# Release waits of the expert-weight ring loads around the matrix that is staged partly outside the ring

A Trainium2 kernel in raw Bass, reviewed for correctness before it was run.

## The reference

~~~python
import math
import jax, jax.numpy as jnp
from jax import lax
import numpy as np
D_MODEL = 1024
BATCH = 1
SEQ = 256
DEPTH = 1
DEC_BATCH = 8
DEC_SEQ = 8
PAST_LEN = 2048
PAGE_SIZE = 128
D_MIX = D_MODEL
D_CONV = D_MIX // 2
D_HGRN = D_MIX - D_CONV
CONV_WIDTH = 3
CONV_GROUPS = 8
HGRN_EXPAND = 128
HGRN_HEADS = D_HGRN // HGRN_EXPAND
DK = HGRN_EXPAND
DV = D_HGRN // HGRN_HEADS
CHUNK = 64
N_EXPERTS = 32
TOP_K = 4
D_FF = D_MODEL
SWIGLU_LIMIT = 7.0
SWIGLU_ALPHA = 1.702
EPS = 1e-6
D_PROJ = 3 * D_CONV + 4 * D_HGRN
kernel_name = "hybrid_shortconv_hgrn2_moe_step"
def rmsnorm(x, w):
    xf = x.astype(jnp.float32)
    y = xf * lax.rsqrt(jnp.mean(xf * xf, axis=-1, keepdims=True) + EPS)
    return (y * w.astype(jnp.float32)).astype(x.dtype)
def short_conv(u, buf, conv_w, conv_b):
    L = u.shape[1]
    upad = jnp.concatenate([buf.astype(u.dtype), u], axis=1)
    out = (conv_w[0] * upad[:, 0:L] + conv_w[1] * upad[:, 1:L + 1]
           + conv_w[2] * upad[:, 2:L + 2] + conv_b)
    return out, upad[:, -(CONV_WIDTH - 1):]
def hgrn2_chunked(q, logf, k, v, s0):
    B, L, H, _ = q.shape
    c = math.gcd(CHUNK, L)
    n = L // c
    def blocks(a):
        return a.reshape(B, n, c, H, a.shape[-1]).transpose(1, 0, 2, 3, 4)
    mask = jnp.tril(jnp.ones((c, c), dtype=bool))[None, :, :, None, None]
    def step(S, inp):
        qc, lfc, kc, vc = inp
        A = jnp.cumsum(lfc, axis=1)
        inter = jnp.einsum('bthk,bhkv->bthv', qc * jnp.exp(A), S)
        diff = A[:, :, None] - A[:, None, :]
        decay = jnp.exp(jnp.where(mask, diff, -jnp.inf))
        scores = jnp.einsum('bthk,bshk,btshk->bths', qc, kc, decay)
        intra = jnp.einsum('bths,bshv->bthv', scores, vc)
        AL = A[:, -1]
        S_new = (jnp.exp(AL)[..., None] * S
                 + jnp.einsum('bshk,bshv->bhkv', kc * jnp.exp(AL[:, None] - A), vc))
        return S_new, inter + intra
    S_fin, o = lax.scan(step, s0, (blocks(q), blocks(logf), blocks(k), blocks(v)))
    o = o.transpose(1, 0, 2, 3, 4).reshape(B, L, H, DV)
    return o, S_fin
def moe(h, router_w, router_b, w_gate, b_gate, w_up, b_up, w_down, b_down):
    Bsz, L, D = h.shape
    t = h.reshape(Bsz * L, D)
    logits = (t @ router_w + router_b).astype(jnp.float32)
    vals, idx = lax.top_k(logits, TOP_K)
    gates = jax.nn.softmax(vals, axis=-1)
    combine = jnp.einsum('tk,tke->te', gates, jax.nn.one_hot(idx, N_EXPERTS, dtype=jnp.float32))
    y = jnp.zeros((Bsz * L, D), jnp.float32)
    for e in range(N_EXPERTS):
        a = jnp.minimum((t @ w_gate[e] + b_gate[e]).astype(jnp.float32), SWIGLU_LIMIT)
        u = jnp.clip((t @ w_up[e] + b_up[e]).astype(jnp.float32), -SWIGLU_LIMIT, SWIGLU_LIMIT)
        hid = ((u + 1.0) * a * jax.nn.sigmoid(SWIGLU_ALPHA * a)).astype(t.dtype)
        y = y + combine[:, e:e + 1] * (hid @ w_down[e] + b_down[e]).astype(jnp.float32)
    return y.astype(h.dtype).reshape(Bsz, L, D)
def layer(x, conv_state, hgrn_state, lb, norm_mix_w, w_in, conv_w, conv_b, gnorm_w, w_out,
          norm_ffn_w, router_w, router_b, w_gate, b_gate, w_up, b_up, w_down, b_down):
    B, L, _ = x.shape
    h = rmsnorm(x, norm_mix_w)
    proj = h @ w_in
    bg, cg, v_c, q, f, i, g = jnp.split(
        proj, np.cumsum([D_CONV, D_CONV, D_CONV, D_HGRN, D_HGRN, D_HGRN])[:].tolist(), axis=-1)
    conv_out, new_conv = short_conv(cg * v_c, conv_state, conv_w, conv_b)
    y_conv = bg * conv_out
    ff = f.astype(jnp.float32)
    lbf = lb.astype(jnp.float32)
    logf = jnp.log(lbf + (1.0 - lbf) * jax.nn.sigmoid(ff))
    k = (1.0 - lbf) * jax.nn.sigmoid(-ff)
    heads = lambda a: a.astype(jnp.float32).reshape(B, L, HGRN_HEADS, -1)
    o, new_hgrn = hgrn2_chunked(heads(q), heads(logf), heads(k), heads(i),
                                hgrn_state.astype(jnp.float32))
    o = o * lax.rsqrt(jnp.mean(o * o, axis=-1, keepdims=True) + EPS)
    o = o.reshape(B, L, D_HGRN) * gnorm_w.astype(jnp.float32) * jax.nn.silu(g.astype(jnp.float32))
    mix = jnp.concatenate([y_conv, o.astype(x.dtype)], axis=-1) @ w_out
    x = x + mix
    x = x + moe(rmsnorm(x, norm_ffn_w), router_w, router_b, w_gate, b_gate, w_up, b_up,
                w_down, b_down)
    return x, new_conv, new_hgrn
def setup_inputs(seed: int = 0) -> dict:
    key = jax.random.key(seed)
    ks = jax.random.split(key, 24)
    nrm = lambda k, s, sc: jax.random.normal(k, s, jnp.float32) * sc
    return {
        "x_prompt": nrm(ks[0], (BATCH, SEQ, D_MODEL), 1.0),
        "x_sample": nrm(ks[1], (DEC_BATCH, DEC_SEQ, D_MODEL), 1.0),
        "state_conv": nrm(ks[2], (DEPTH, DEC_BATCH, CONV_WIDTH - 1, D_CONV), 1.0),
        "state_hgrn": nrm(ks[3], (DEPTH, DEC_BATCH, HGRN_HEADS, DK, DV), 0.3),
        "lb_logits": nrm(ks[4], (DEPTH + 1, D_HGRN), 0.5),
        "norm_mix_w": 1.0 + nrm(ks[5], (DEPTH, D_MODEL), 0.02),
        "w_in": nrm(ks[6], (DEPTH, D_MODEL, D_PROJ), D_MODEL ** -0.5),
        "conv_w": nrm(ks[7], (DEPTH, CONV_WIDTH, D_CONV), CONV_WIDTH ** -0.5),
        "conv_b": nrm(ks[8], (DEPTH, D_CONV), 0.01),
        "gnorm_w": 1.0 + nrm(ks[9], (DEPTH, D_HGRN), 0.02),
        "w_out": nrm(ks[10], (DEPTH, D_MIX, D_MODEL), D_MIX ** -0.5),
        "norm_ffn_w": 1.0 + nrm(ks[11], (DEPTH, D_MODEL), 0.02),
        "router_w": nrm(ks[12], (DEPTH, D_MODEL, N_EXPERTS), D_MODEL ** -0.5),
        "router_b": nrm(ks[13], (DEPTH, N_EXPERTS), 0.01),
        "w_gate": nrm(ks[14], (DEPTH, N_EXPERTS, D_MODEL, D_FF), D_MODEL ** -0.5),
        "b_gate": nrm(ks[15], (DEPTH, N_EXPERTS, D_FF), 0.01),
        "w_up": nrm(ks[16], (DEPTH, N_EXPERTS, D_MODEL, D_FF), D_MODEL ** -0.5),
        "b_up": nrm(ks[17], (DEPTH, N_EXPERTS, D_FF), 0.01),
        "w_down": nrm(ks[18], (DEPTH, N_EXPERTS, D_FF, D_MODEL), D_FF ** -0.5),
        "b_down": nrm(ks[19], (DEPTH, N_EXPERTS, D_MODEL), 0.01),
        "final_norm_w": 1.0 + nrm(ks[20], (D_MODEL,), 0.02),
    }
def reference(x_prompt, x_sample, state_conv, state_hgrn, lb_logits, norm_mix_w, w_in, conv_w,
              conv_b, gnorm_w, w_out, norm_ffn_w, router_w, router_b, w_gate, b_gate, w_up,
              b_up, w_down, b_down, final_norm_w):
    lb_all = jnp.cumsum(jax.nn.softmax(lb_logits.astype(jnp.float32), axis=0), axis=0)
    xp, xs = x_prompt, x_sample
    conv_p, hgrn_p, conv_s, hgrn_s = [], [], [], []
    for l in range(DEPTH):
        w = (norm_mix_w[l], w_in[l], conv_w[l], conv_b[l], gnorm_w[l], w_out[l], norm_ffn_w[l],
             router_w[l], router_b[l], w_gate[l], b_gate[l], w_up[l], b_up[l], w_down[l],
             b_down[l])
        zc = jnp.zeros((BATCH, CONV_WIDTH - 1, D_CONV), x_prompt.dtype)
        zh = jnp.zeros((BATCH, HGRN_HEADS, DK, DV), jnp.float32)
        xp, cp, hp = layer(xp, zc, zh, lb_all[l], *w)
        xs, cs, hs = layer(xs, state_conv[l], state_hgrn[l], lb_all[l], *w)
        conv_p.append(cp)
        hgrn_p.append(hp.astype(x_prompt.dtype))
        conv_s.append(cs.astype(state_conv.dtype))
        hgrn_s.append(hs.astype(state_hgrn.dtype))
    y_prompt = rmsnorm(xp, final_norm_w)
    y_sample = rmsnorm(xs, final_norm_w)
    return (y_prompt, y_sample, jnp.stack(conv_p), jnp.stack(hgrn_p), jnp.stack(conv_s),
            jnp.stack(hgrn_s))
_drawn_inputs = setup_inputs
def setup_inputs(seed=0):
    import zlib
    import numpy as np
    out = dict(_drawn_inputs(seed))
    spreads = {}
    factors = {'b_gate': 8.0, 'b_up': 22.028, 'b_down': 8.0, 'final_norm_w': 8.622}
    for name, (base, spread) in spreads.items():
        noise = np.random.default_rng([zlib.crc32(name.encode()), seed]).standard_normal(out[name].shape)
        drawn = base * np.exp(spread * noise) if base else spread * noise
        out[name] = __import__('jax').numpy.asarray(drawn.astype(out[name].dtype))
    for name, factor in factors.items():
        out[name] = (out[name] * factor).astype(out[name].dtype)
    return out
~~~

## The kernel before

This version failed with a data race:

~~~text
RaceCondition: Single-core race (core 0)
WRITE(ring) without proper synchronization with prior op READ(ring) which is PE instruction #749, but this WRITE is only synchronized with PE instructions through #748. The current op is SDMA packets on HWDGE queue of SP (qSPDynamicHW) engines 0,1,2,3,4,5,6,7,8,9,10,11,12,13,14,15 (#54 on engine 0).
Prior Instruction I-3502 :  PE Matmult wait:S[late_in2]>=R[PE_tmp_3280] out=[dt.float32@ps_set+512:[[4096, 64], [1, 512]]] in=[dt.float32@ring_set+18432:[[32768, 128], [8, 128], [1, 4]], dt.float32@R3_set+2624:[[4608, 128], [1, 64]]] start_tensor_calc=False stop_tensor_calc=False tile_size=(128, 64) tile_position=(0, 0) 
Current Instruction I-143 :  SP DMACopy wait:S[w_used]>=19 out=[dt.float32@ring_set+16384:[[32768, 128], [1, 4096]]] in=[dt.float32@in_w_down_set+2097152:[[8192, 128], [1, 4096]]] queue=qSPDynamicHW mode=Copy oob_is_err=True cce_op=AluOpType.bypass single_packet=False ant_dge_precooked=True  update:S[ring_in8]+=16
~~~

Parts that the change does not touch are left out, as marked.

~~~python
import concourse.bass as bass
from concourse import mybir
from contextlib import ExitStack
def hybrid_shortconv_hgrn2_moe_step(nc, A):
    f32, bf16, u8 = mybir.dt.float32, mybir.dt.bfloat16, mybir.dt.uint8
    i32, u32 = mybir.dt.int32, mybir.dt.uint32
    ALU, ACT, AX = mybir.AluOpType, mybir.ActivationFunctionType, mybir.AxisListType
    D = 1024
    KT = D // 128
    NP, NSEQ, LS = 256, 8, 8
    NT = NP + NSEQ * LS
    TOK = [(0, 128), (128, 128), (256, 64)]
    NH = 4
    E = 32
    SLOTS = 64
    ROUNDS = NT // SLOTS
    HALF = D // 2
    WIDE = [D, D, HALF]
    TOPK = 4
    LIMIT, ALPHA, EPS = 7.0, 1.702, 1e-6
    NLEV = 7
    NR = 16
    W_CHUNK = {"f": (2, 8), "q": (4, 6), "i": (6, 10), "g": (8, 12), "cg": (10, 2), "vc": (12, 4), "bg": (14, 0)}
    L_S0, L_BIAS, L_WOUT, L_EXP = 0, 18, 20, 24
    LPE = 12
    PER_BODY = 4
    BODIES = E // PER_BODY
    MPB = 3 * PER_BODY
    FINE = 2
    FIRST = 4
    WOUT_MATRIX = 3
# ... lines 32 to 34 left out
    UNITS = ([("f", h) for h in range(NH)] + [("q", h) for h in range(NH)]
             + [("i", c, b) for c in range(2) for b in range(2)] + [("i", 0, 2)] + [("g", h) for h in range(NH)]
             + [("cg", c) for c in range(NH)] + [("vc", c) for c in range(NH)] + [("bg", c) for c in range(NH)])
    UIDX = {u: n for n, u in enumerate(UNITS)}
    UNITS_OF = [(len(UNITS) + 1) // 2, len(UNITS) // 2]
    STEPS = ([("lev", l, p) for l in range(NLEV + 1) for p in range(2)] + [("pause",), ("cross",)] + [("o", h) for h in range(NH)]
             + [("ss", h) for h in range(NH)] + [("ktok",), ("pause",), ("stp",)] + [("sts", p) for p in range(2)])
    STEPS[10:10] = [("s0q", p) for p in range(2)]
    SCHED = []
# ... lines 44 to 50 left out
    LGB = [5, 0, 1]
    LAST = [0, 6, 3]
# ... lines 53 to 57 left out
    with ctx:
        def sb(name, shape, dt=f32):
            return ctx.enter_context(nc.sbuf_tensor(name, shape, dt))
        def sem(name):
            return ctx.enter_context(nc.semaphore(name))
# ... lines 63 to 89 left out
        sc = view(R3, 1280, "p (h t) -> p h t", shape=(4, 448), h=4)
        busy = R3[:, 1280:1600].bitcast(bf16)
        v = view(R3, 3072, "p (b d) -> p b d", shape=(3, 512), b=3)
        xs = [view(R1, 2560, shape=(D,)), view(R1, 3584, shape=(D,)), view(R2, 0, shape=(HALF,))]
        histRows = view(R3, 3072, shape=(512,))
        maskIn = view(R3, 3584, "p (l t) -> p l t", shape=(NLEV, 128), l=NLEV)
        h2f = view(R3, 0, "p (b d) -> p b d", shape=(2, D), b=2)
        kTok = view(R3, 1280, "p (n d) -> p n d", shape=(10, 128), n=10)
        stP = view(R3, 0, "p (h d) -> p h d", shape=(4, 128), h=4)
        tailT = view(R3, 4096, shape=(512,))
        x2T = view(R3, 3072, "p (k t) -> p k t", shape=(8, 128), k=8)
        ga, gs, gu, gt, xgs, xgT, hidT, yrest, hid = [view(R3, 512 * n, shape=(512,)) for n in range(9)]
        ysb = R1[:, 4608:5120].bitcast(bf16).rearrange("p (s d) -> p s d", s=2)
        ysb = [ysb[:, 0, :], ysb[:, 1, :], R4[:, 2240:2496].bitcast(bf16)]
        cv = view(R4, 0, "p (c t) -> p c t", shape=(4, NT), c=4)
        u = view(R4, 1280, "p (c t) -> p c t", shape=(4, NT + 2 + 2 * NSEQ), c=4)
        junk = view(R4, 0, shape=(D,))
        bias3 = R4[:, 0:1536].bitcast(bf16).rearrange("p (m d) -> p m d", m=3)
        oh = view(R4, 1536, "p (b k e) -> p b k e", shape=(3, TOPK, E), b=3, k=TOPK)
        PT = R4[:, 1920:1920 + NT].bitcast(bf16).rearrange("p (n t) -> p n t", n=2)
        consts = sb("consts", [128, 128 * 4 + 34 + 8 + 8 + 32])
        ident, tri, ones, iota2 = [consts[:, 128 * n:128 * n + 128] for n in range(4)]
        expCol = consts[:, 512:546]
        roundStart = consts[:, 546:554]
        seqMask = consts[:, 554:562]
        expId = consts[:, 562:594]
        levMask = sb("levMask", [128, NLEV, 128], u8)
        fold = sb("fold", [128, 64])
        halfIota = sb("halfIota", [128, 4 * SLOTS])
        levMaskS = sc[:, 3, 384:432].bitcast(u8).rearrange("p (l t) -> p l t", l=3)
        trib = sb("trib", [128, 128], bf16)
        onesb = sb("onesb", [128, 128], bf16)
        identb = sb("identb", [128, 128], bf16)
        gates = sb("gates", [128, 2, 3])
        rw = sb("rw", [128, 8, E])
        rb = sb("rb", [128, E])
        parRows = sb("parRows", [52, 128])
        par = sb("par", [128, 52])
        lbW = sb("lbW", [128, 5, 4])
        lb = sb("lb", [128, 4])
        oml = sb("oml", [128, 4])
        epsT = sb("epsT", [128, 1])
        tail = sb("tail", [128, 4, 18])
        st = sb("st", [128, 24])
        f8 = sb("f8", [128, 4, NSEQ])
        lg = sb("lg", [128, 3, E])
        mx = sb("mx", [128, 3, 8])
        mi = sb("mi", [128, 3, 8], u32)
        ex = sb("ex", [128, 3, 4])
        comb = sb("comb", [128, 3, E + 1])
        sel = sb("sel", [128, 3, E], bf16)
        posm = sb("posm", [128, 3, E + 1])
        cmax = sb("cmax", [128, 1])
        roundsT = sb("rounds", [128, 1], i32)
        P = sb("P", [128, 4, 2 * SLOTS], bf16)
        eh = sb("eh", [128, 2, SLOTS], bf16)
        ps = ctx.enter_context(nc.psum_tensor("ps", [128, 8, 512], f32))
        ringIn = [sem(f"ring_in{s}") for s in range(NR)]
        lateIn = [sem(f"late_in{g}") for g in range(4)]
        endIn = sem("end_in")
        earlyIn, woutUsed = sem("early_in"), sem("wout_used")
        startIn = [sem(f"start_in{n}") for n in range(2)]
        xIn = [sem(f"x_in{b}") for b in range(3)]
        constIn, maskInSem, parIn, routerIn, histIn = sem("const_in"), sem("mask_in"), sem("par_in"), sem("router_in"), sem("hist_in")
        s0In, biasIn, fnwIn = sem("s0_in"), sem("bias_in"), sem("fnw_in")
        s0Out, stOut, tailOut, yOut = sem("s0_out"), sem("state_out"), sem("tail_out"), sem("y_out")
        parMM, histMM, xTMM, projMM, levMM, oMM = sem("par_mm"), sem("hist_mm"), sem("xT_mm"), sem("proj_mm"), sem("lev_mm"), sem("o_mm")
        s0qMM, s0qOut = sem("s0q_mm"), sem("s0q_out")
        ssMM, kTokMM, stPMM, stSMM, tailMM = sem("ss_mm"), sem("ktok_mm"), sem("stp_mm"), sem("sts_mm"), sem("tail_mm")
        woutMM, x2TMM, lgMM, posMM = sem("wout_mm"), sem("x2T_mm"), sem("lg_mm"), sem("pos_mm")
        wUsed = sem("w_used")
        xgMM, gtMM, xgTMM, hidTMM, scatMM = sem("xg_mm"), sem("gt_mm"), sem("xgT_mm"), sem("hidT_mm"), sem("scat_mm")
        unitOut = [sem(f"unit_out{n}") for n in range(2)]
        ssqDone, rootDone, expDone = sem("ssq_done"), sem("root_done"), sem("lbexp_done")
        gSig, crossOut, oSq, oRoot = sem("gsig"), sem("cross_out"), sem("osq"), sem("oroot")
        kTokOut, tailTOut = sem("ktok_out"), sem("tailT_out")
        ssq2Done, root2Done, x2TOut, exDone, partDone = (sem("ssq2"), sem("root2"), sem("x2T_out"), sem("ex_done"),
                                                          sem("part_done"))
        sigDone, xgOut, gtOut, hidTOut = sem("sig_done"), sem("xg_out"), sem("gt_out"), sem("hidT_out")
        finSq, finRoot = sem("fin_sq"), sem("fin_root")
        step = sem("dve_step")
        parOut, scaleDone, hTOut, levOut, kScaled = sem("par_out"), sem("scale_done"), sem("hT_out"), sem("lev_out"), sem("k_scaled")
        f8Out, mixDone, stPOut, stSOut = sem("f8_out"), sem("mix_done"), sem("stp_out"), sem("sts_out")
        x2Done, resid, mxDone, selDone, posOut = (sem("x2_done"), sem("resid"), sem("mx_done"),
                                                         sem("sel_done"), sem("pos_out"))
        h2Parts, roundsDone, histOut, epsOut, maskOut = (sem("h2_parts"), sem("rounds_done"), sem("hist_out"), sem("eps_out"),
                                                         sem("mask_out"))
        prep, gatesDone, aDone, uDone, tDone = sem("prep"), sem("gates_done"), sem("a_done"), sem("u_done"), sem("t_done")
        hidDone, xgTOut, accDone = sem("hid_done"), sem("xgT_out"), sem("acc_done")
        posShift, zeroed, moeDone, finDone, normed = sem("pos_shift"), sem("zeroed"), sem("moe_done"), sem("fin_done"), sem("normed")
        lastMM = sem("last_mm")
        yHigh, yRest, yMid, yLow = sem("y_high"), sem("y_rest"), sem("y_mid"), sem("y_low")
        aloneP, aloneV, aloneT = sem("alone_pool"), sem("alone_dve"), sem("alone_pe")
        warm = sem("warm")
        busyOut = sem("busy_out")
        identIn, foldOut, foldMM, finFoldMM, earlyP = sem("ident_in"), sem("fold_out"), sem("fold_mm"), sem("fin_fold_mm"), sem("early_p")
        rwOut, fnwMM = sem("rw_out"), sem("fnw_mm")
        vSelDone, s0Scaled, tailIn, biasDone, biasPart, biasRest, ehDone = (sem("vsel_done"), sem("s0_scaled"), sem("tail_in"),
                                                                  sem("bias_done"), sem("bias_part"), sem("bias_rest"), sem("eh_done"))
        w_in = A["w_in"][0].rearrange("(k p) n -> p k n", p=128)
        w_out = A["w_out"][0].rearrange("(k p) n -> p k n", p=128)
        w_exp = [A[n][0].rearrange("e (p j) n -> e p (j n)", j=8) for n in ("w_gate", "w_up", "w_down")]
        b_exp = [A[n][0] for n in ("b_gate", "b_up", "b_down")]
        s0 = ring[:, L_S0:L_S0 + 2, :].rearrange("p s (n d) -> p (s n) d", d=128)
        s0v = s0.rearrange("p (b h) d -> p b h d", h=NH)
        biasRaw = ring[:, L_BIAS % NR:L_BIAS % NR + 2, :].rearrange("p s n -> p (s n)")
        def slot_k(L, cols):
            return ring[:, L % NR, :].rearrange("p (k n) -> p k n", n=cols)
        def later_blocks(ap, l):
            lead = " ".join("abc"[:len(ap.shape) - 1])
            v = ap.rearrange(f"{lead} (n two t) -> {lead} n two t", two=2, t=1 << (l - 1))
            return v[:, :, 1, :] if len(ap.shape) == 2 else v[:, :, :, 1, :]
        START = 1
        def bank(h):
            return 2 + 2 * (h % 2) + h // 2
        def credit(eng, *sems):
            for s in sems:
                eng.sem_inc(s, START)
        def count_of_rounds(eng):
            return eng.value_load(roundsT[0:1, :], min_val=1, max_val=ROUNDS)
        def further_rounds(eng, one_round, close_round=lambda r: None, rounds=None):
            rounds = count_of_rounds(eng) if rounds is None else rounds
            with eng.If(rounds > 1):
                close_round(0)
                with eng.Fori(1, ROUNDS) as r:
                    with eng.If(rounds > r):
                        one_round(r)
                        close_round(r)
                        eng.nop()
                    with eng.Else():
                        eng.nop()
                eng.nop()
            with eng.Else():
                eng.nop()
        block = ctx.enter_context(nc.Block())
        @block.sync
        def _(sp):
            def load_matrix(e, m, s):
                sp.dma_start(ring[:, s:s + 4, :].rearrange("p s n -> p (s n)"), w_exp[m][e]).then_inc(ringIn[s], 16)
            def load_half(e, m, s, half, arrived):
                at = 2 * half
                sp.dma_start(ring[:, s + at:s + at + 2, :].rearrange("p s n -> p (s n)"),
                             w_exp[m][e, :, 4 * D * half:4 * D * half + 4 * D]).then_inc(arrived, 16)
            def load_quarter(e, m, s, n, arrived, at=None):
                to = ring[:, s + (n if at is None else at), :]
                sp.dma_start(to, w_exp[m][e, :, 2 * D * n:2 * D * n + 2 * D]).then_inc(arrived, 16)
            def load_extra(e, m, arrived):
                sp.dma_start(extra, w_exp[m][e, :, 0:2 * D]).then_inc(arrived, 16)
            def load_rest(e, m, s, n0, n, arrived):
                sp.dma_start(ring[:, s + n0 - 1:s + n0 - 1 + n, :].rearrange("p s n -> p (s n)"),
                             w_exp[m][e, :, 2 * D * n0:2 * D * (n0 + n)]).then_inc(arrived, 16)
            def load_in(L, col):
                sp.dma_start(slot_k(L, 256), w_in[:, :, 256 * col:256 * col + 256]).then_inc(ringIn[L % NR], 16)
            for b, (t0, n) in enumerate(TOK[:2]):
                sp.dma_start(xb[b], A["x_prompt"][0, t0:t0 + n, :]).then_inc(xIn[b], 16)
            sp.dma_start(ident, A["consts"][:, 0:128]).then_inc(identIn, 16)
            xs_in = A["x_sample"].rearrange("s t d -> (s t) d")
            for half in range(2):
                sp.dma_start(xb[2][64 * half:64 * half + 64], xs_in[:, HALF * half:HALF * half + HALF]).then_inc(xIn[2], 16)
            sp.dma_start(consts[:, 128:], A["consts"][:, 128:]).then_inc(constIn, 16)
            sp.wait_ge(xIn[0], 16)
            for kind in ("f", "q", "i", "g"):
                for j in range(2):
                    load_in(W_CHUNK[kind][0] + j, W_CHUNK[kind][1] + j)
            sp.dma_start(s0, A["state_hgrn"][0].rearrange("b h k v -> k (b h) v")).then_inc(s0In, 16)
            for kind in ("cg", "vc", "bg"):
                for j in range(2):
                    load_in(W_CHUNK[kind][0] + j, W_CHUNK[kind][1] + j)
            sp.wait_ge(projMM, load_done(L_BIAS + 1 - NR))
            for m in range(3):
                for part in range(4):
                    sp.dma_start(biasRaw[32 * part:32 * part + 32, D * m:D * m + D], b_exp[m]).then_inc(biasIn, 16)
            for c in range(4):
                sp.wait_ge(projMM, load_done(L_WOUT + c - NR))
                sp.dma_start(slot_k(L_WOUT + c, D), w_out[:, 2 * c:2 * c + 2, :]).then_inc(ringIn[(L_WOUT + c) % NR], 16)
            for i in range(MPB):
                L = L_EXP + 4 * i
                s, e, m = L % NR, i // 3, i % 3
                if i == WOUT_MATRIX:
                    for n in range(4):
                        sp.wait_ge(*((woutUsed, n + 1) if n < 3 else (woutMM, 3)))
                        load_quarter(e, m, s, n, ringIn[s] if n == 3 else earlyIn)
                    sp.sem_inc(lateIn[s // 4], 16)
                elif i < 4:
                    for before in range(L - NR, L - NR + 4):
                        if before in (L_S0 + NR, L_S0 + NR + 1):
                            sp.wait_ge(s0Out, 16)
                        elif before in (L_BIAS, L_BIAS + 1):
                            sp.wait_ge(biasDone, 1)
                        else:
                            sp.wait_ge(projMM, load_done(before))
                    load_matrix(e, m, s)
                    sp.sem_inc(lateIn[s // 4], 16)
                elif i == FIRST:
                    sp.wait_ge(woutMM, 3)
                    load_extra(e, m, ringIn[s])
                    for n, arrived in enumerate((startIn[0], lateIn[s // 4], startIn[1])):
                        sp.wait_ge(wUsed, n + 1 + START)
                        load_quarter(e, m, s, n + 1, arrived, n)
                else:
                    sp.wait_ge(wUsed, 4 * (i - 4) + 2 + START)
                    load_half(e, m, s, 0, ringIn[s])
                    sp.wait_ge(wUsed, 4 * (i - 4) + 4 + START)
                    load_half(e, m, s, 1, lateIn[s // 4])
            sp.sem_inc(endIn, 16)
            def body(first, it, halves=False, ends=False):
                for i in range(MPB):
                    s, e, m = (L_EXP + 4 * i) % NR, it * PER_BODY + i // 3, i % 3
                    used = lambda n: (first + 4 * (i - 4) + n) + it * (LPE * PER_BODY) + START
                    if i == FIRST:
                        load_extra(e, m, ringIn[s])
                        if halves:
                            sp.wait_ge(wUsed, used(1))
                            load_rest(e, m, s, 1, 1, startIn[0])
                            sp.wait_ge(wUsed, used(3))
                            load_rest(e, m, s, 2, 2, lateIn[s // 4])
                        else:
                            sp.wait_ge(wUsed, used(3))
                            load_rest(e, m, s, 1, 3, startIn[0])
                            sp.sem_inc(lateIn[s // 4], 16)
                        sp.sem_inc(startIn[1], 16)
                    elif halves:
                        sp.wait_ge(wUsed, used(2))
                        load_half(e, m, s, 0, ringIn[s])
                        if ends and i == MPB - 1:
                            sp.wait_ge(wUsed, used(3))
                            load_quarter(e, m, s, 2, lateIn[s // 4])
                            sp.wait_ge(wUsed, used(4))
                            load_quarter(e, m, s, 3, endIn)
                        else:
                            sp.wait_ge(wUsed, used(4))
                            load_half(e, m, s, 1, lateIn[s // 4])
                    else:
                        sp.wait_ge(wUsed, used(4))
                        load_matrix(e, m, s)
                        sp.sem_inc(lateIn[s // 4], 16)
                if not ends:
                    sp.sem_inc(endIn, 16)
            with sp.Fori(1, BODIES - FINE) as it:
                body(0, it)
            for n in range(BODIES - FINE, BODIES):
                body(0, n, halves=True, ends=n == BODIES - 1)
            sp.wait_ge(roundsDone, 1)
            def all_loads(r):
                with sp.Fori(0, BODIES) as it:
                    body(r * (LPE * E), it)
            further_rounds(sp, all_loads)
            yp = A["y_prompt"][0].rearrange("(b p) d -> b p d", p=128)
            ys = A["y_sample"].rearrange("s t d -> (s t) d")
            for b in range(2):
                sp.wait_ge(finDone, b + 1)
                sp.dma_start(yp[b], yout[:, b, :]).then_inc(yOut, 16)
            sp.wait_ge(finDone, 3)
            for half in range(2):
                sp.dma_start(ys[:, HALF * half:HALF * half + HALF], yout[64 * half:64 * half + 64, 2, 0:HALF]).then_inc(yOut, 16)
            sp.wait_ge(yOut, 64)
            sp.wait_ge(s0Out, 16)
            sp.wait_ge(stOut, 16)
            sp.wait_ge(tailOut, 32)
        @block.gpsimd
        def _(pool):
            credit(pool, ehDone)
            pool.wait_ge(xIn[2], 32)
            pool.dma_start(rw[:], A["router_w"][0].rearrange("(k p) e -> p k e", p=128)).then_inc(routerIn, 16)
            pool.dma_start(rb[:], A["router_b"][0].partition_broadcast(128)).then_inc(routerIn, 16)
            pool.wait_ge(s0qMM, 2)
            pool.wait_ge(f8Out, 1)
            for h in range(NH):
                pool.tensor_tensor(s0v[:, :, h, :], s0v[:, :, h, :], f8[:, h, :].unsqueeze(2).broadcast_to([128, 8, 128]),
                                   ALU.mult).then_inc(s0Scaled, 1)
            pool.wait_ge(oMM, NH)
            for p in range(2):
                pool.tensor_tensor(vSel[p], v[:, 2, 128 * p:128 * p + 128].unsqueeze(1).broadcast_to([128, 4, 128]),
                                   seqMask[:, 0:4].unsqueeze(2).broadcast_to([128, 4, 128]), ALU.mult).then_inc(vSelDone, 1)
            pool.wait_ge(stSOut, NH)
            pool.dma_start(A["new_hgrn_sample"][0].rearrange("b h k v -> k (b h) v"), s0).then_inc(s0Out, 16)
            for n in range(2):
                pool.wait_ge(unitOut[n], UNITS_OF[n])
            pool.tensor_copy(tail[:, :, 0:2], u[:, :, NP:NP + 2])
            pool.tensor_copy(tail[:, :, 2:18].rearrange("p c (s w) -> p c s w", w=2),
                             u[:, :, NP + 2:].rearrange("p c (s w) -> p c s w", w=10)[:, :, :, 8:10]).then_inc(tailIn, 1)
            pool.wait_ge(woutMM, 3)
            for half in range(2):
                w = A["final_norm_w"][HALF * half:HALF * half + HALF]
                pool.dma_start(fnwRow[32 * half:32 * half + 1, :], w.unsqueeze(0)).then_inc(fnwIn, 16)
            def pick(value, par):
                pool.sem_inc(aloneP, 1)
                pool.tensor_copy(eh[:, par, :], expCol[:, value].broadcast_to([128, SLOTS])).then_inc(ehDone, 1)
            pool.wait_ge(tailIn, 1)
            def one_round(r):
                pool.wait_ge(ehDone, r * (E + 1) + START)
                pool.wait_ge(wUsed, r * (LPE * E) + START)
                pick(slice(0, 1), 0)
                with pool.Fori(0, BODIES) as it:
                    for j in range(PER_BODY):
                        pool.wait_ge(wUsed, r * (LPE * E) + (it * (LPE * PER_BODY) + LPE * j) + START)
                        pick(bass.ds(it * PER_BODY + (j + 1), 1), (j + 1) % 2)
            one_round(0)
            pool.wait_ge(roundsDone, 1)
            further_rounds(pool, one_round)
        @block.scalar
        def _(act):
            credit(act, sigDone, xgOut, gtOut, hidTOut, yHigh, yMid)
            act.dma_start(parRows[:], A["par_rows"]).then_inc(parIn, 16)
            act.dma_start(histRows[0:16, :], A["state_conv"][0].rearrange("b w c -> (b w) c")).then_inc(histIn, 16)
            act.wait_ge(epsOut, 1)
            act.activation(st[:, 22:23], epsT[:], ACT.Sqrt).then_inc(warm, 1)
            for b in range(3):
                act.wait_ge(xIn[b], 16 if b < 2 else 32)
                if b:
                    act.wait_ge(ssqDone, b)
                act.activation(junk[:, 0:WIDE[b]], xb[b], ACT.Square, accum_out=st[:, b:b + 1]).then_inc(ssqDone, 1)
                if b < 2:
                    act.wait_ge(ssqDone, b + 1)
                    total = st[:, b:b + 1]
                else:
                    act.wait_ge(foldMM, 1)
                    total = ps[:, 7, 0:1]
                act.activation(st[:, 3 + b:4 + b], total, ACT.Sqrt, bias=epsT[:], scale=1.0 / D).then_inc(rootDone, 1)
            act.dma_start(maskIn, A["lev_mask"]).then_inc(maskInSem, 16)
            act.wait_ge(parOut, 2)
            act.activation(lbW[:, 1:3, :], lbW[:, 1:3, :], ACT.Exp).then_inc(expDone, 1)
            for item in SCHED:
                kind = item[0]
                if kind in ("f", "q", "i", "g", "cg"):
                    n = UIDX[item]
                    src = ps[:, n % 2, 0:NT]
                    act.wait_ge(projMM, n + 1)
                    out = unitOut[n % 2]
                if kind == "f":
                    h = item[1]
                    act.activation(fdec[:, h, :], src, ACT.Sigmoid)
                    act.activation(kS[:, h, :], src, ACT.Sigmoid, scale=-1.0).then_inc(out, 1)
                elif kind == "q":
                    act.activation(q[:, item[1], :], src, ACT.Copy).then_inc(out, 1)
                elif kind == "i":
                    _, c, b = item
                    act.wait_ge(maskOut, 1)
                    if b < 2:
                        act.activation(v[:, b, 256 * c:256 * c + 256], ps[:, n % 2, 0:256], ACT.Copy).then_inc(out, 1)
                    else:
                        act.activation(v[:, 2, 0:256], ps[:, n % 2, 0:256], ACT.Copy).then_inc(out, 1)
                elif kind == "g":
                    act.activation(g[:, item[1], :], src, ACT.Sigmoid).then_inc(gSig, 1)
                elif kind == "cg":
                    act.activation(cv[:, item[1], :], src, ACT.Copy).then_inc(out, 1)
                elif kind == "cross":
                    act.wait_ge(levMM, 2 * (NLEV + 1) + 1)
                    act.activation(sc[:, :, 256:384], ps[:, 6, :].rearrange("p (h t) -> p h t", h=4), ACT.Copy)\
                       .then_inc(crossOut, 1)
                elif kind == "o":
                    h = item[1]
                    act.wait_ge(oMM, h + 1)
                    act.activation(sc[:, h, 0:NT], ps[:, bank(h), 0:NT], ACT.Square).then_inc(oSq, 1)
                elif kind == "ss":
                    h = item[1]
                    act.wait_ge(ssMM, h + 1)
                    act.activation(sc[:, h, 0:NT], ps[:, 6 + h % 2, 0:NT], ACT.Sqrt, bias=epsT[:], scale=1.0 / 128).then_inc(oRoot, 1)
                elif kind == "ktok":
                    act.wait_ge(kTokMM, 1)
                    act.wait_ge(mixDone, NH)
                    act.activation(kTok[:, 0:8, :].rearrange("p n d -> p (n d)"), ps[:, 6:8, :].rearrange("p a n -> p (a n)"),
                                   ACT.Copy)
                    act.activation(kTok[:, 8:10, :].rearrange("p n d -> p (n d)"), ps[:, 2, 0:256], ACT.Copy).then_inc(kTokOut, 1)
                elif kind == "stp":
                    act.wait_ge(stPMM, 1)
                    act.activation(stP.rearrange("p h d -> p (h d)"), ps[:, 6, :], ACT.Copy).then_inc(stPOut, 1)
            act.wait_ge(stPOut, 1)
            act.dma_start(A["new_hgrn_prompt"][0, 0].rearrange("h k v -> k h v"), stP).then_inc(stOut, 16)
            b3 = bias3.rearrange("p m d -> p (m d)")
            act.wait_ge(biasIn, 16 * 12)
            act.wait_ge(tailIn, 1)
            act.activation(b3, biasRaw[:, 0:3 * D], ACT.Copy).then_inc(biasPart, 1)
            act.wait_ge(biasRest, 1)
            act.activation(b3[64:128], biasRaw[64:128, 0:3 * D], ACT.Copy).then_inc(biasPart, 1)
            act.wait_ge(biasRest, 2)
            act.activation(b3[96:128], biasRaw[96:128, 0:3 * D], ACT.Copy).then_inc(biasDone, 1)
            act.wait_ge(stOut, 16)
            def square2(b):
                act.wait_ge(x2Done, b + 1)
                if b == 2:
                    act.wait_ge(h2Parts, 1)
                act.activation(h2f[:, b % 2, 0:WIDE[b]], xb[b], ACT.Square, accum_out=st[:, 9 + b:10 + b]).then_inc(ssq2Done, 1)
            def root2(b):
                if b < 2:
                    act.wait_ge(ssq2Done, b + 1)
                    total = st[:, 9 + b:10 + b]
                else:
                    act.wait_ge(foldMM, 2)
                    total = ps[:, 4, 0:1]
                act.activation(st[:, 12 + b:13 + b], total, ACT.Sqrt, bias=epsT[:], scale=1.0 / D).then_inc(root2Done, 1)
            def part(b, p):
                act.wait_ge(resid if p else normed, b + 1)
                act.activation(h2p[:, p, b, 0:WIDE[b]], h2f[:, b % 2, 0:WIDE[b]], ACT.Copy).then_inc(partDone, 1)
            def exps(b):
                act.wait_ge(mxDone, b + 1)
                act.activation(ex[:, b, :], lg[:, b, 0:4], ACT.Exp).then_inc(exDone, 1)
            def bring_table(func, n):
                act.wait_ge(warm, n)
                act.activation(st[:, 22:23], epsT[:], func).then_inc(warm, 1)
            bring_table(ACT.Sqrt, 1)
            square2(0)
            root2(0)
            part(0, 0)
            part(0, 1)
            square2(1)
            root2(1)
            part(1, 0)
            part(1, 1)
            square2(2)
            root2(2)
            part(2, 0)
            part(2, 1)
            act.wait_ge(tailMM, 1)
            act.activation(tailT[0:18, :], ps[0:18, 7, :], ACT.Copy).then_inc(tailTOut, 1)
            act.wait_ge(tailTOut, 1)
            act.dma_start(A["new_conv_prompt"][0, 0], tailT[0:2, :]).then_inc(tailOut, 16)
            act.dma_start(A["new_conv_sample"][0].rearrange("b w c -> (b w) c"), tailT[2:18, :]).then_inc(tailOut, 16)
            def one_round(r):
                p0, e0 = r * (E + 1), r * E
                def keep_rows(m):
                    act.wait_ge(xgMM, m + 1 + START)
                    act.wait_ge(xgTMM, m + START)
# ... lines 513 to 523 left out
                with act.Fori(0, BODIES) as it:
                    for j in range(PER_BODY):
# ... lines 526 to 531 left out
                        act.wait_ge(hidTMM, e + 1 + START)
                        act.wait_ge(wUsed, e * LPE + START)
                        act.activation(hidT, ps[:, 4, :], ACT.Copy).then_inc(hidTOut, 1)
                        keep_slots(m, e * 3 + 3, (j + 1) % 2)
                        act.wait_ge(wUsed, e * LPE + LPE + START)
                        act.wait_ge(scatMM, e * 3 + 3 + START)
                        act.activation(ysb[0], ps[:, 2, :], ACT.Copy).then_inc(yHigh, 1)
# ... lines 539 to 557 left out
        def _(dve):
# ... lines 559 to 567 left out
            TT, TS, STT = dve.tensor_tensor, dve.tensor_scalar, dve.scalar_tensor_tensor
# ... lines 569 to 580 left out
            LB, CW, CB, GN, NM, NF, NG = 0, 8, 20, 24, 28, 36, 44
# ... lines 582 to 732 left out
            WB = [0, 2, 4]
# ... lines 734 to 821 left out
            def one_round(r):
# ... lines 823 to 870 left out
                with dve.Fori(0, BODIES) as it:
                    for j in range(PER_BODY):
# ... lines 873 to 875 left out
                        add_rows(p0 + (it * PER_BODY + j), e, (j + 1) % 2)
                        dve.wait_ge(wUsed, e * LPE + 4 + START)
                        TS(ga, ps[:, 0, :], LIMIT, None, ALU.min).then_inc(aDone, 1)
                        dve.wait_ge(aDone, e + 1 + START)
                        dve.wait_ge(sigDone, e + 1 + START)
                        TT(gt, ga, gs, ALU.mult).then_inc(tDone, 1)
                        dve.wait_ge(wUsed, e * LPE + 8 + START)
                        TS(gu, ps[:, 1, :], LIMIT, -LIMIT, ALU.min, ALU.max).then_inc(uDone, 1)
                        dve.wait_ge(tDone, e + 1 + START)
# ... lines 885 to 914 left out
        def _(pe):
            MM, TR = pe.matmul, pe.transpose
            credit(pe, wUsed, xgMM, gtMM, xgTMM, hidTMM, scatMM)
            def keep_busy(n):
                for _ in range(n):
# ... lines 920 to 948 left out
            for item in SCHED:
                kind = item[0]
                if item in UIDX:
# ... lines 952 to 955 left out
                    if kind == "i":
                        _, c, b = item
                        t0, nt = TOK[b]
                        L = l0 + c
# ... lines 960 to 1078 left out
            def wout(b, k_tiles):
                t0, n = TOK[b]
                for k in k_tiles:
                    L = L_WOUT + k // 2
# ... lines 1083 to 1169 left out
            def one_round(r):
# ... lines 1171 to 1201 left out
                def product(mat, bank, lhs, e, it, j, between=(), operand=None):
# ... lines 1203 to 1208 left out
                    for k in range(KT):
# ... lines 1210 to 1214 left out
                        if k == 4:
                            pe.wait_ge(lateIn[s // 4], (r * BODIES + it) * (16 * MPB // 4) + 16 * (i // 4) + 16)
                        if k in (2, 6) and i == FIRST:
                            pe.wait_ge(startIn[k // 4], (r * BODIES + it) * 16 + 16)
                        if k == 6 and i == MPB - 1:
                            pe.wait_ge(endIn, (r * BODIES + it) * 16 + 16)
                        home = ring[:, s, :] if i != FIRST else extra if k < 2 else ring[:, (s - 1) % NR, :]
                        w = home[:, D * (k % 2):D * (k % 2) + D]
                        for half in range(2):
                            ins = MM(shape(ps[64 * half:64 * half + 64, bank, :]), lhs(k), cols(w, half),
                                     start=False, stop=(k == KT - 1))
                        if k % 2:
                            ins.then_inc(wUsed, 1)
                            if k // 2 < len(between):
                                between[k // 2]()
# ... lines 1230 to 1302 left out
_IN = ["x_prompt", "x_sample", "state_conv", "state_hgrn", "w_in", "w_out", "router_w", "router_b", "w_gate", "b_gate",
       "w_up", "b_up", "w_down", "b_down", "final_norm_w"]
_ROWS = ["lb_logits", "conv_w", "conv_b", "gnorm_w", "norm_mix_w", "norm_ffn_w"]
_OUT = [("y_prompt", (1, 256, 1024)), ("y_sample", (8, 8, 1024)), ("new_conv_prompt", (1, 1, 2, 512)),
        ("new_hgrn_prompt", (1, 1, 4, 128, 128)), ("new_conv_sample", (1, 8, 2, 512)),
        ("new_hgrn_sample", (1, 8, 4, 128, 128))]
def _constants():
    import numpy as np
    p = np.arange(128)
    slots = np.tile(np.arange(1, 65), 2)
# ... lines 1313 to 1320 left out
def kernel(**inputs):
# ... lines 1322 to 1330 left out
    aps = {n: nc.dram_tensor("in_" + n, a.shape, mybir.dt.from_np(a.dtype), kind="ExternalInput").ap()
           for n, a in arrays.items()}
    for n, shape in _OUT:
        aps[n] = nc.dram_tensor(n, shape, mybir.dt.float32, kind="ExternalOutput").ap()
# ... lines 1335 to 1338 left out
~~~

## The change

Expert weights stream through a 16-slot SBUF ring, four slots per matrix. In each body, matrix `FIRST` keeps its first quarter in `extra` and its other three quarters one slot lower, so its load can start before the ring group is wholly free. The edit makes the half-matrix load that next reuses that group wait for the third `wUsed` step of matrix `FIRST` instead of the second. It is applied both in the opening pass and in the finely split last bodies.

~~~diff
--- before.py
+++ after.py
@@ -286,9 +286,9 @@
                     for n, arrived in enumerate((startIn[0], lateIn[s // 4], startIn[1])):
                         sp.wait_ge(wUsed, n + 1 + START)
                         load_quarter(e, m, s, n + 1, arrived, n)
                 else:
-                    sp.wait_ge(wUsed, 4 * (i - 4) + 2 + START)
+                    sp.wait_ge(wUsed, 4 * (i - 4) + (3 if i == FIRST + 4 else 2) + START)
                     load_half(e, m, s, 0, ringIn[s])
                     sp.wait_ge(wUsed, 4 * (i - 4) + 4 + START)
                     load_half(e, m, s, 1, lateIn[s // 4])
             sp.sem_inc(endIn, 16)
@@ -308,9 +308,9 @@
                             load_rest(e, m, s, 1, 3, startIn[0])
                             sp.sem_inc(lateIn[s // 4], 16)
                         sp.sem_inc(startIn[1], 16)
                     elif halves:
-                        sp.wait_ge(wUsed, used(2))
+                        sp.wait_ge(wUsed, used(3 if i == FIRST + 4 else 2))
                         load_half(e, m, s, 0, ringIn[s])
                         if ends and i == MPB - 1:
                             sp.wait_ge(wUsed, used(3))
                             load_quarter(e, m, s, 2, lateIn[s // 4])
~~~

## The check

The check is the build for the chip, then a run in the instruction-level simulator with its race detector on. The run must end, and the outputs must be finite and agree with the reference within bounds. The ways it can end:

A. it passes
B. a data race: two accesses to the same memory (SBUF, PSUM or DRAM) that nothing orders, a PSUM bank conflict among them
C. a semaphore race: a wait that different increments can meet, or an increment or clear that is not ordered with a wait and can change what the wait sees
D. deadlock or hang: instructions wait on each other for ever, whether the build finds the cycle, the simulator stops, or the run times out
E. NaN or inf turns up in an output or on the way
F. wrong values: finite, but they differ from the reference by more than the check allows
G. a read of memory that was never written or still holds another tile's data, or an access out of bounds
H. the build refuses the kernel: no space, an operand or instruction that the hardware rules do not allow, or a check of the builder such as low-precision accumulation
I. the chip stops the program with an error

## The review, before the run

**Changed wait, opening pass.** Matrix `i` starts at slot `(24 + 4*i) % 16`, so `i` = 0, 4 and 8 share slots 8–11. For `i == FIRST` the PE reads `extra if k < 2 else ring[:, (s - 1) % NR, :]`. Its four `wUsed` steps therefore free `extra`, slot 8, slot 9 and slot 10 in turn. Half 0 of matrix 8 writes slots 8 and 9, which needs step 3.

The old wait was 4*4+2+1 = 19, the value in the tool message, and it left the `k` = 4, 5 reads of slot 9 open. The new wait is 20, met only after `k` = 5. Half 1 writes slots 10 and 11 and waits for 21. Slot 10 is free by then, and slot 11 was last read by matrix 0. Safe.

**Same place in later bodies.**
- Plain bodies reload matrix 8 whole after `used(4)`. Safe.
- Split bodies now use `used(3)` for half 0 and `used(4)` for half 1. Safe.
- Further rounds call `body` without `halves`, so they take the plain path.

**Load of matrix `FIRST` itself.**
- Opening pass: quarter `n+1` goes to slot 8+n after step n+1 of matrix 0, which freed that slot.
- Plain body: slots 8–10 are written after `used(3)`.
- Split body: slot 8 after `used(1)`, slots 9 and 10 after `used(3)`.
- `load_extra` has no wait of its own in a body. The preceding `i` = 3 load waited for matrix 11 of the previous body, long after `extra` was read.

**Other ring reuse.** Matrix 0 of the next body follows matrix 8, which uses the ordinary layout, so half 0 after `used(2)` is right. The last matrix splits its second half after `used(3)` and `used(4)`, one slot each. Safe.

**Counts.**
- `endIn`: 16 from the opening pass, 5×16 from the loop, 16 from body 6 and 16 by DMA in body 7. That is 128, the value the PE wants at `it` = 7.
- `lateIn`: three additions of 16 per group per body, matching `16 * MPB // 4` = 48.
- `startIn[0]` and `startIn[1]`: one addition of 16 each per body on every path. In split bodies `startIn[1]` is raised at once, but the `lateIn` wait at `k == 4` already covers both remaining quarters.

**Deadlock.** The wait for 20 needs matrix 4 through `k` = 5. Everything that needs is issued earlier on SP: `extra`, `startIn[0]` and `lateIn[2]`. Waits stay monotonic, 17 for the end of matrix 7, then 20, then 21. No cycle.

**Least trusted place.** `load_extra` signals `ringIn[s]`, the semaphore that matrix 0's load also signals. In a body it is issued once matrix 11 is done, perhaps before the PE has passed its `ringIn[8]` wait for matrix 0. The Trainium skill's DMA page warns that two transfers in flight on one semaphore can fill a count early, since 16 engines finish independently.

Here three whole matrices lie between the two loads on the same queue, so each engine has about 12 MB of shared traffic between its two increments. The opening pass has the same unordered pair, and the previous run went past it into matrix 4 without a complaint. The later bodies had not been reached.

**Data and numerics.** `load_quarter`, `load_rest` and `load_half` slice the 8·D row in the same `j` order the PE uses. The edit changes no operand, shape or dtype. It only delays loads whose arrival the PE waits for, so it cannot introduce an uninitialised read. The buffer behind `extra` is declared in omitted lines. Its first write was already accepted by the detector, and its later ring-side uses are ordered above.

Chances: A 0.79, B 0.07, C 0.05, D 0.02, E 0.01, F 0.03, G 0.01, H 0.01, I 0.01.

Forecast: A.

## The result

The version failed with a semaphore race.

~~~text
SemaphoreRace: SP (I-198) increments semaphore 108:ring_in8 from 80 to 96 and is not ordered after PE (I-3283)'s wait for it >= 80, which can be met by SP (I-175) (incremented it to 80) and also by this update: on hardware the wait may pass after either.
~~~

## The repair

A later version passed the same check. Against the failing version:

~~~diff
--- before.py
+++ after.py
@@ -276,42 +276,42 @@
                             sp.wait_ge(s0Out, 16)
                         elif before in (L_BIAS, L_BIAS + 1):
                             sp.wait_ge(biasDone, 1)
                         else:
                             sp.wait_ge(projMM, load_done(before))
                     load_matrix(e, m, s)
                     sp.sem_inc(lateIn[s // 4], 16)
                 elif i == FIRST:
                     sp.wait_ge(woutMM, 3)
-                    load_extra(e, m, ringIn[s])
-                    for n, arrived in enumerate((startIn[0], lateIn[s // 4], startIn[1])):
+                    load_extra(e, m, startIn[0])
+                    for n, arrived in enumerate((ringIn[s], lateIn[s // 4], startIn[1])):
                         sp.wait_ge(wUsed, n + 1 + START)
                         load_quarter(e, m, s, n + 1, arrived, n)
                 else:
                     sp.wait_ge(wUsed, 4 * (i - 4) + (3 if i == FIRST + 4 else 2) + START)
                     load_half(e, m, s, 0, ringIn[s])
                     sp.wait_ge(wUsed, 4 * (i - 4) + 4 + START)
                     load_half(e, m, s, 1, lateIn[s // 4])
             sp.sem_inc(endIn, 16)
             def body(first, it, halves=False, ends=False):
                 for i in range(MPB):
                     s, e, m = (L_EXP + 4 * i) % NR, it * PER_BODY + i // 3, i % 3
                     used = lambda n: (first + 4 * (i - 4) + n) + it * (LPE * PER_BODY) + START
                     if i == FIRST:
-                        load_extra(e, m, ringIn[s])
+                        load_extra(e, m, startIn[0])
                         if halves:
                             sp.wait_ge(wUsed, used(1))
-                            load_rest(e, m, s, 1, 1, startIn[0])
+                            load_rest(e, m, s, 1, 1, ringIn[s])
                             sp.wait_ge(wUsed, used(3))
                             load_rest(e, m, s, 2, 2, lateIn[s // 4])
                         else:
                             sp.wait_ge(wUsed, used(3))
-                            load_rest(e, m, s, 1, 3, startIn[0])
+                            load_rest(e, m, s, 1, 3, ringIn[s])
                             sp.sem_inc(lateIn[s // 4], 16)
                         sp.sem_inc(startIn[1], 16)
                     elif halves:
                         sp.wait_ge(wUsed, used(3 if i == FIRST + 4 else 2))
                         load_half(e, m, s, 0, ringIn[s])
                         if ends and i == MPB - 1:
                             sp.wait_ge(wUsed, used(3))
                             load_quarter(e, m, s, 2, lateIn[s // 4])
                             sp.wait_ge(wUsed, used(4))
@@ -1204,24 +1204,28 @@
                     for half in range(2):
                         MM(shape(ps[64 * half:64 * half + 64, bank, :]), eh[:, j % 2, :], cols(bias3[:, mat, :], half),
                            start=True, stop=False)
                     if operand:
                         pe.wait_ge(*operand)
                     for k in range(KT):
                         n = LPE * j + 4 * mat + k // 2
                         s = (L_EXP + n) % NR
                         i = 3 * j + mat
-                        if k == 0:
+                        if k == 0 and i == FIRST:
+                            pe.wait_ge(startIn[0], (r * BODIES + it) * 16 + 16)
+                        if k == 2 and i == FIRST:
+                            pe.wait_ge(ringIn[s - 1], (r * BODIES + it) * (16 * PER_BODY * LPE // NR) + ring_value(L_EXP + n - 1))
+                        if k == 0 and i != FIRST:
                             pe.wait_ge(ringIn[s], (r * BODIES + it) * (16 * PER_BODY * LPE // NR) + ring_value(L_EXP + n))
                         if k == 4:
                             pe.wait_ge(lateIn[s // 4], (r * BODIES + it) * (16 * MPB // 4) + 16 * (i // 4) + 16)
-                        if k in (2, 6) and i == FIRST:
-                            pe.wait_ge(startIn[k // 4], (r * BODIES + it) * 16 + 16)
+                        if k == 6 and i == FIRST:
+                            pe.wait_ge(startIn[1], (r * BODIES + it) * 16 + 16)
                         if k == 6 and i == MPB - 1:
                             pe.wait_ge(endIn, (r * BODIES + it) * 16 + 16)
                         home = ring[:, s, :] if i != FIRST else extra if k < 2 else ring[:, (s - 1) % NR, :]
                         w = home[:, D * (k % 2):D * (k % 2) + D]
                         for half in range(2):
                             ins = MM(shape(ps[64 * half:64 * half + 64, bank, :]), lhs(k), cols(w, half),
                                      start=False, stop=(k == KT - 1))
                         if k % 2:
                             ins.then_inc(wUsed, 1)
~~~

## Which parts matter

Each of these was run through the same check:

- the repair without its part at lines 285 to 286 (from `load_extra(e, m, ringIn[s])`) of the failing version: passed the check
- the repair without its part at lines 1213 to 1213 (from `if k == 0:`) of the failing version: passed the check
- the repair without its part at lines 1217 to 1218 (from `if k in (2, 6) and i == FIRST:`) of the failing version: passed the check
- only the part of the repair at lines 300 to 303 (from `load_extra(e, m, ringIn[s])`) of the failing version: deadlocked ("DeadlockException: Deadlock detected! / simulate(): machine quiescent with 22 timeline(s) still parked — deadlock: /   core 0 I-1909: parked on SemWait { wait: SyncWait { sync_type: semaphore, id: 157, ant_name: Some("w_used"), wait_mode: sem_ge_reg, wait_value: None, wait_reg: Some("DVE_tmp_1906") }, receive_overhead_ns: 7 }")
- only the part of the repair at lines 1217 to 1218 (from `if k in (2, 6) and i == FIRST:`) of the failing version: failed with a data race ("RaceCondition: Single-core race (core 0) / READ(ring) without proper synchronization with prior op WRITE(ring) that updates start_in0 to 16, but this READ only waited on start_in0 >= 0. The prior op is SDMA packets on HWDGE queue of SP (qSPDynamicHW) engines 0,1,2,3,4,5,6,7,8,9,10,11,12,13,14,15 (#45 on engine 0). / Prior Instruction I-125 :  SP DMACopy wait:S[w_used]>=2 out=[dt.float32@ring_set+16384:[[32768, 128], [1, 2048]]] in=[dt.float32@in_w_up_set+1050624:[[8192, 128], [1, 2048]]] queue=qSPDynamicHW mode=Copy oob_is_err=True cce_op=AluOpType.bypas")
- the repair without its part at lines 308 to 308 (from `load_rest(e, m, s, 1, 3, startIn[0])`) of the failing version: failed with a semaphore race ("SemaphoreRace: PE (I-3492) waits for semaphore $123 start_in0 >= 32, which can be met by SP (I-198) (incremented it to 32) and also by SP (I-206) (incremented it to 48): on hardware the wait may pass after either.")

## Why

**The fault.** Two loads early in a plain body signal `ringIn[8]`. These are `load_matrix` for matrix 0 and, in the same body, `load_extra(e, m, ringIn[s])` for matrix `FIRST`. The second has no wait of its own.

Count `ring_in8`. The opening pass leaves it at 64: the first `g` chunk, matrix 0, the extra quarter and half 0 of matrix 8, 16 each. In trip `it` = 1, matrix 0 takes it to 80 and `load_extra` takes it to 96.

The PE's wait for matrix 0 in that trip is for 48 + 32 = 80. `ring_value` is in omitted lines, but the tool's 80 fits this count. So I-175 is the matrix 0 load. I-198 is the `load_extra`; it reappears as the update of `start_in0` to 32 once that load's signal is moved.

What orders I-198? The last SP wait before it is matrix 3's `used(4)`: 4*(3-4) + 4 + 48 + 1 = 49. With the credit of 1, the count reaches 49 at the last `wUsed` step of matrix 11 in body 0. The PE's wait for 80 comes after that step in its own order. SP may therefore raise the count to 96 before the PE has passed the wait. Either update can meet it, as the tool says.

An ordinary load of matrix 4 would wait for steps of matrix 0 in the same body, which the PE takes only after that wait. Staging the first quarter in `extra` removed that wait and with it the ordering.

The 2-to-3 edit has no part in this. It ordered the slot 9 read, so the run got past the earlier data race and reached the later bodies.

**What cures it.** The body lines do: `load_extra(e, m, startIn[0])`, with `ringIn[s]` moved to the two `load_rest` calls.
- `ring_in8` now goes from 80 to 96 behind `used(3)`, a `wUsed` count of 52 in trip 1; split bodies use `used(1)`. Both name steps of matrix 0, taken after the PE's wait.
- `start_in0` goes from 16 to 32 behind the count of 49, when body 0's wait for 16 is long past.

This is real ordering and not silencing.

**The partial runs.**
- Lines 300 to 303 alone deadlock. In plain bodies nothing then signals `ringIn[8]` for matrix 4. By the code, the PE waits for 96 at matrix 4, before any of its steps. SP would reach 96 only at matrix 8's load, later in SP's order, behind `used(4)`, which needs matrix 4's fourth step. The tool prints only a `w_used` waiter, which this would starve.
- Without line 308, extra quarter and rest both signal `startIn[0]` unordered: 32 by I-198, 48 by I-206. Line 308 is needed.
- Lines 285 to 286 are not needed; the check passes without them.
- Line 1213 is not needed. With it left out, the PE waits for `ringIn[8]` at `k` = 0, which the rest load now signals after the extra quarter on the same queue and the same 16 engines.
- Lines 1217 to 1218 are not needed. Alone they make a data race, since the `start_in0` wait that guards slot 8 is lost.

Lines 300 to 303 with 308, and nothing else, look enough for this check by the counts; not run.

**Not settled.** The opening pass has a similar pair (32 and then 48); the last wait before the second is for `woutMM`, and the check accepts it. The printed code does not show why.

## On a chip

It could do harm in principle: the Trainium skill's DMA page says that when two transfers in flight share a semaphore, the later one's early engine completions can fill the earlier one's count, so the PE could start on matrix 0 before it has all landed. It would take some engine finishing three further matrices and the extra quarter before another finished matrix 0, and no run shows that happening.

## The review in hindsight

The review found the very pair, including that `load_extra` could be issued "perhaps before the PE has passed its `ringIn[8]` wait for matrix 0". It then gave C 0.05.

The step that went wrong is "Here three whole matrices lie between the two loads on the same queue, so each engine has about 12 MB of shared traffic between its two increments." Distance in traffic was taken for ordering. The check asks for a chain of waits, and the review's own "perhaps" had already granted that the PE's wait might not have been passed. The figure is also the total over 16 engines, about 0.75 MB each.

The second support, "the previous run went past it into matrix 4 without a complaint", carried an unexplained pass from the opening pass over to bodies which, as the next sentence says, "had not been reached".

Earlier, the missing wait on `load_extra` was closed with "long after `extra` was read". That settles the reuse of the buffer, but not that of the semaphore. Computing matrix 3's `used(4)` = 49 for `it` = 1 and placing it against the PE's wait for 80 shows the update unordered before any run. The counts of `lateIn`, `startIn` and `endIn` were totals that balance; the order of updates against each wait was worked out for none of them.

The findings on the edited wait itself were right: 20 orders slot 9, and the data race did not return.

## What to carry to other kernels

When a load is moved earlier because its buffer is free sooner, check its completion semaphore separately: the dropped wait may have been what kept that increment behind the consumer's previous wait. For every increment, find the chain of waits that puts it after each earlier wait that it could meet in place of an increment which that wait counts, or after those counted increments; balanced totals and much traffic in between are not such a chain. When a signal is moved to another semaphore, check every path: here the plain body's rest load left behind gave a deadlock or a new semaphore race, though the opening pass left behind passed the check.
